# A change to a kernel

A Trainium2 kernel in Tile. Each change is traced through the code before it is run; then its result is given, and at the end why.

## The inputs

From the reference program:

~~~python
D_MODEL = 1024
BATCH = 1
SEQ = 2048
DEPTH = 1
HEAD_DIM = 64
MIX_WIDTH = D_MODEL
FOX_HEADS = (MIX_WIDTH // 2) // HEAD_DIM
SWA_Q_HEADS = (MIX_WIDTH // 2) // HEAD_DIM
SWA_KV_HEADS = 2
SWA_GROUP = SWA_Q_HEADS // SWA_KV_HEADS
WINDOW = 128
Q_BLOCK = 128
ROPE_THETA = 10000.0
RMS_EPS = 1e-6
FOX_W = FOX_HEADS * HEAD_DIM
SWA_W = SWA_Q_HEADS * HEAD_DIM
SWA_KV_W = SWA_KV_HEADS * HEAD_DIM
IN_SIZES = (FOX_W, FOX_W, FOX_W, FOX_HEADS, FOX_W, SWA_W, SWA_KV_W, SWA_KV_W, SWA_W)
IN_WIDTH = FOX_W * 4 + FOX_HEADS + SWA_W * 2 + SWA_KV_W * 2
kernel_name = "hybrid_fox_swa_sink_parallel_heads"
_drawn_inputs = setup_inputs
def setup_inputs(seed: int = 0) -> dict:
    key = jax.random.key(seed)
    ks = jax.random.split(key, 12)
    x = jax.random.normal(ks[0], (BATCH, SEQ, D_MODEL), jnp.float32)
    c = jax.random.normal(ks[1], (BATCH, D_MODEL), jnp.float32)
    positions = jnp.broadcast_to(jnp.arange(SEQ, dtype=jnp.int32)[None, :], (BATCH, SEQ))
    w_ada = jax.random.normal(ks[2], (DEPTH, D_MODEL, 3 * D_MODEL), jnp.float32) * (0.5 * D_MODEL ** -0.5)
    b_ada = jax.random.normal(ks[3], (DEPTH, 3 * D_MODEL), jnp.float32) * 0.02
    g_pre = 1.0 + 0.1 * jax.random.normal(ks[4], (DEPTH, D_MODEL), jnp.float32)
    w_in = jax.random.normal(ks[5], (DEPTH, D_MODEL, IN_WIDTH), jnp.float32) * D_MODEL ** -0.5
    b_fgate = jax.random.uniform(ks[6], (DEPTH, FOX_HEADS), jnp.float32, 1.0, 4.0)
    sinks = jax.random.normal(ks[7], (DEPTH, SWA_Q_HEADS), jnp.float32)
    w_out = jax.random.normal(ks[8], (DEPTH, MIX_WIDTH, D_MODEL), jnp.float32) * MIX_WIDTH ** -0.5
    g_post = 1.0 + 0.1 * jax.random.normal(ks[9], (DEPTH, D_MODEL), jnp.float32)
    return {"x": x, "c": c, "positions": positions, "w_ada": w_ada, "b_ada": b_ada,
            "g_pre": g_pre, "w_in": w_in, "b_fgate": b_fgate, "sinks": sinks,
            "w_out": w_out, "g_post": g_post}
def setup_inputs(seed=0):
    import zlib
    import numpy as np
    out = dict(_drawn_inputs(seed))
    spreads = {}
    factors = {'sinks': 8.0}
    for name, (base, spread) in spreads.items():
        noise = np.random.default_rng([zlib.crc32(name.encode()), seed]).standard_normal(out[name].shape)
        drawn = base * np.exp(spread * noise) if base else spread * noise
        out[name] = __import__('jax').numpy.asarray(drawn.astype(out[name].dtype))
    for name, factor in factors.items():
        out[name] = (out[name] * factor).astype(out[name].dtype)
    return out
~~~

## The kernel

This version passes the check below. Parts that the changes do not touch are left out, as marked.

~~~python
import math
from contextlib import ExitStack
import concourse.bass as bass
import concourse.tile as tile
from concourse import mybir
from concourse.bass_isa import ReduceOp
from concourse.masks import make_identity
from concourse._compat import with_exitstack
F32 = mybir.dt.float32
F32R = mybir.dt.float32r
F16 = mybir.dt.float16
BF16 = mybir.dt.bfloat16
# ... lines 13 to 16 left out
P = 128
S = 2048
D = 1024
KT = D // P
NB = S // P
CH = 512
NCH = S // CH
HALF = 1024
EPS = 1e-6
PS_SCALE = 2.0 ** -25
NEG = -1.0e30
W_AHEAD = 400
EVAC_AHEAD = 1000
ROPE_AHEAD = 300
LIFT = 10.0 * math.log(2.0)
LIFT_A = 3.0 * math.log(2.0)
XA, XB, XC = 2.0 ** 15, 2.0 ** 6, 2.0 ** -5
XM, XR, VW = 66, 69, 129
TWO_PI = 2.0 * math.pi
OFF_QA, OFF_KA, OFF_VA, OFF_FA, OFF_ZA = 0, 512, 1024, 1536, 1544
OFF_QB, OFF_KB, OFF_VB, OFF_ZB = 2056, 2568, 2696, 2824
# ... lines 38 to 54 left out
):
    nc = tc.nc
    V, A, G, PE, SP = nc.vector, nc.scalar, nc.gpsimd, nc.tensor, nc.sync
# ... lines 58 to 60 left out
    PSUM = bass.MemoryType.PSUM
    dram = ctx.enter_context(tc.tile_pool(name="dram", bufs=1, space=DRAM))
    ph1 = ExitStack()
    ps_mm = ph1.enter_context(tc.tile_pool(name="ps_mm", bufs=2, space=PSUM, reuse_waits="tile"))
    ps_s = ph1.enter_context(tc.tile_pool(name="ps_s", bufs=2, space=PSUM, reuse_waits="tile"))
    ps_pv = ph1.enter_context(tc.tile_pool(name="ps_pv", bufs=2, space=PSUM, reuse_waits="tile"))
    const = ctx.enter_context(tc.tile_pool(name="const", bufs=1))
    small = ctx.enter_context(tc.tile_pool(name="small", bufs=4))
    o_d = [dram.tile([CH, D], F32, name=f"o_d{t}") for t in range(NCH)]
    z_d = dram.tile([KT, P, S], F32, name="z_d")
    gg_d = dram.tile([P, D], F32, name="gg_d")
    def sm(n, tag):
        return small.tile([P, n], F32, tag=tag, name=tag)
# ... lines 74 to 77 left out
    def rsqrt_mean(dst, ss, n):
# ... lines 79 to 84 left out
        for it in range(3):
            t = sm(n, "rs_t")
            V.tensor_tensor(t[:], y[:], y[:], op=ALU.mult)
            V.tensor_tensor(t[:], t[:], v[:], op=ALU.mult)
            V.tensor_scalar(t[:], t[:], -0.5, 1.5, op0=ALU.mult, op1=ALU.add)
            y2 = dst if it == 2 else sm(n, "rs_y")
            V.tensor_tensor(y2[:], y[:], t[:], op=ALU.mult)
            y = y2
# ... lines 93 to 100 stand in the diff
    pH = const.tile([P, 1], F32, name="pH")
    Gp = const.tile([P, KT], F32, name="Gp")
    Shp = const.tile([P, KT], F32, name="Shp")
    def load_w(pieces, name, width=P, dst=None, floor=None):
        raw = wpool.tile([P, KT, width], F32, tag=f"wraw{width}", name=f"wr_{name}")
        o = 0
        for col0, n in pieces:
            SP.dma_start(raw[:, :, o:o + n], w_in0[:, col0:col0 + n].rearrange("(k p) n -> p k n", p=P))
            o += n
        with tc.high_priority(offset=W_AHEAD):
# ... lines 111 to 114 left out
            pw = sm(1, "w_pw")
            pow2_floor(pw[:], mx2[:], "w_p2")
            if floor is not None:
                V.tensor_tensor(pw[:], pw[:], floor[:], op=ALU.max)
            sw = sm(1, "w_sw")
            V.reciprocal(sw[:], pw[:])
# ... lines 121 to 127 stand in the diff
    def kappa(pw, name):
        kap = const.tile([P, 1], F32, name=f"kap_{name}")
        V.tensor_scalar(kap[:], pw[:], pH[:], 0.125, op0=ALU.mult, op1=ALU.mult)
        return kap
    ident = const.tile([P, P], F32, name="ident")
    identb = const.tile([P, P], BF16, name="identb")
    identh = const.tile([P, P], F16, name="identh")
    dmaskT = const.tile([P, P], BF16, name="dmaskT")
    lift = const.tile([P, 1], F32, name="lift")
    pfl = const.tile([P, 1], F32, name="pfl")
    csum = const.tile([P, 8, NB], F32, name="csum")
    dmask = const.tile([P, P], BF16, name="dmask")
    bmask = const.tile([P, 2 * P], F32, name="bmask")
    bfg = const.tile([P, 8], F32, name="bfg")
    snk = const.tile([P, 8], F32, name="snk")
    with tc.tile_pool(name="start", bufs=1) as st, tc.tile_pool(name="xin", bufs=7) as xin, \
            tc.tile_pool(name="hst", bufs=3) as hst, tc.tile_pool(name="wad", bufs=2) as wad:
# ... lines 145 to 161 left out
        pt = ps_mm.tile([P, CH], F32, tag="mm", name="pt")
# ... lines 163 to 179 left out
        pm = ps_mm.tile([P, CH], F32, tag="mm", name="pm")
# ... lines 181 to 203 left out
        early = {}
        for ci in range(NCH):
# ... lines 206 to 246 left out
        with tc.high_priority(offset=ROPE_AHEAD):
# ... lines 248 to 301 left out
            pg = ps_mm.tile([P, CH], F32, tag="mm", name="pg")
# ... lines 303 to 318 left out
        pf = ps_mm.tile([P, NB, 2, 8], F32, tag="mm", name="pf")
# ... lines 320 to 337 left out
        pc = ps_mm.tile([P, CH], F32, tag="mm", name="pc")
        PE.matmul(pc[:, 0:P], triu[:], lsf, start=True, stop=True)
        PE.matmul(pc[:, P:2 * P], ones[:], lsf, start=True, stop=True)
        cm = st.tile([P, 2, NB, 8], F32, name="cm")
        V.tensor_copy(cm[:].rearrange("p a t h -> p (a t h)"), pc[:, 0:2 * P])
        tot = st.tile([P, 8], F32, name="tot")
        V.memset(tot[:], 0.0)
# ... lines 345 to 511 stand in the diff
        n = next(n for n in order_ if n not in held)
        order_.remove(n)
        order_.append(n)
# ... lines 515 to 571 stand in the diff
        for col0, n in pieces:
            SP.dma_start(raw[:, :, o:o + n], w_in0[:, col0:col0 + n].rearrange("(k p) n -> p k n", p=P))
            o += n
        wq[key] = [raw]
    def w_max(key):
        mx = sm(1, "w_mx")
        V.tensor_reduce(mx[:], wq[key][0][:], axis=AX.XY, op=ALU.max, apply_absolute_value=True)
# ... lines 579 to 585 stand in the diff
        if floor:
            V.tensor_tensor(pw[:], pw[:], pfl[:], op=ALU.max)
# ... lines 588 to 614 stand in the diff
            if k == 0:
                st_[0] = bank(True)
            whl, ps = wq[key], bk[st_[0]][:]
            for n, (a, b) in enumerate(((0, 0), (0, 1), (1, 0))):
# ... lines 619 to 633 stand in the diff
                SP.dma_start(T[0:64, 2:4, cols_], stg[64:128, :, :])
                SP.dma_start(T[64:128, 1, cols_], stg[0:64, 1, :])
# ... lines 636 to 654 stand in the diff
                cv2 = sm(NB, "a_cv")
                V.scalar_tensor_tensor(cv2[:], lk[:, :, col], -x_, cv[:], op0=ALU.mult, op1=ALU.add)
                cv = cv2
    def key_rows(hd, c_):
        ext_rows(lk[:, 4 * c_:4 * c_ + 4, :], Ts[hd % 2][64:XR, 2, c_ * CH:(c_ + 1) * CH])
    mxt = {}
    def max_units(hd, ci):
        T = Ts[hd % 2]
# ... lines 663 to 689 left out
        us = [lambda u=u, pc=pc: seg(u, pc) for u in range(4) for pc in range(ci + 1)]
        us[-1] = lambda f=us[-1]: (f(), rows())
        return us, ext
    class Step:
        def __init__(self, hd, ci, blocks, first, last):
            self.hd, self.ci, self.first, self.last = hd, ci, first, last
            self.blocks, o = [], 0
            for b in blocks:
                u0 = max(0, b - 4 * ci)
                self.blocks.append((b, u0, o))
                o += CH - u0 * P
            self.w = o
        def scores(self):
            T, ci = Ts[self.hd % 2], self.ci
            self.st = ps_st.tile([P, 2 * CH], F32, tag="st", name="sta")
            for b, u0, o in self.blocks:
                w = CH - u0 * P
                kb_ = slice(b * P, (b + 1) * P)
                qc = slice(ci * CH + u0 * P, (ci + 1) * CH)
                diag = b >= 4 * ci
                PE.matmul(self.st[:, o:o + w], T[:, 3, kb_], T[:, 1, qc], start=True, stop=False)
                PE.matmul(self.st[:, o:o + w], T[0:XR, 2, kb_], T[0:XR, 0, qc], start=False, stop=not diag)
                if diag:
# ... lines 713 to 722 stand in the diff
            hd, ph = self.hd, self.ph
            if self.first:
                self.po_[0] = ps_po.tile([P, 4, 65], F32, tag="po", name="poa")
            po = self.po_[0]
            for n, (b, u0, o) in enumerate(self.blocks):
                for u in range(u0, 4):
                    pq = slice(o + (u - u0) * P, o + (u - u0 + 1) * P)
                    PE.matmul(po[:, u, :], ph[:, 0, pq], vt[:, b, hd, 0:65],
                              start=(self.first and n == 0 and u == 0), stop=False)
                    PE.matmul(po[:, u, 0:64], ph[:, 0, pq], vt[:, b, hd, 65:VW], start=False, stop=False)
                    PE.matmul(po[:, u, :], ph[:, 1, pq], vt[:, b, hd, 0:65], start=False,
                              stop=(self.last and n == len(self.blocks) - 1))
# ... lines 735 to 741 stand in the diff
        po_ = {}
    steps = []
    for hd in range(8):
        for ci in range(NCH):
# ... lines 746 to 764 stand in the diff
            us, ext2 = max_units(hd, ci)
# ... lines 766 to 848 stand in the diff
                steps[s + 1].scores()
            stp_.exp32()
            tick()
            if s:
                steps[s - 1].low()
            for u in todo[:half]:
# ... lines 855 to 874 stand in the diff
        return ctx.enter_context(tc.tile_pool(name=name, bufs=bufs, side=side, reuse_waits="tile"))
    wo = out_pool("wo", 1, "right")
    wor = out_pool("wor", 2, "right")
    oin = out_pool("oin", 2, "left")
# ... lines 879 to 887 left out
    for t in range(NB):
        rows_ = slice(t * P, (t + 1) * P)
# ... lines 890 to 903 left out
        ss = sm(2, "y_ss")
        for n in range(2):
            py = ps_mm.tile([P, CH], F32, tag="mm", name="py")
# ... lines 907 to 921 left out
def kernel(**inputs):
# ... lines 923 to 929 left out
    for name in _INS:
        a = _np.ascontiguousarray(inputs[name])
        arrays[f"in_{name}_dram"] = a
        args.append(nc.dram_tensor(f"in_{name}_dram", a.shape, _mybir.dt.from_np(a.dtype), kind="ExternalInput").ap())
    freq = _np.array([[10000.0 ** (-(j % 32) / 32.0)] for j in range(P)], _np.float32)
    arrays["in_freq_dram"] = freq
    args.append(nc.dram_tensor("in_freq_dram", freq.shape, _mybir.dt.from_np(freq.dtype), kind="ExternalInput").ap())
# ... lines 937 to 943 left out
~~~

## The check

Each version is built for the chip and then run in the instruction-level simulator with its race detector on. The run must end, and the outputs must be finite and agree with the reference within bounds. A version can fail by a data race, a semaphore race, a deadlock, NaN or inf, wrong values, a read of memory that it has not written, or a refusal by the build. The simulator fills memory that was never written with NaN and refuses most reads of bytes that still belong to an earlier tile. Tile gives a tile its slot at its first write; tiles of one tag take their slots in the order in which the code first writes them, while other ready work may be reordered; a deadlock over slots is found when the kernel is built.

## Change 1, to the kernel above

~~~diff
--- before.py
+++ after.py
@@ -93,8 +93,9 @@
     right = ExitStack()
     hpool = right.enter_context(tc.tile_pool(name="hpool", bufs=1, side="right"))
     wpool = right.enter_context(tc.tile_pool(name="wpool", bufs=2, side="right"))
+    wpq = right.enter_context(tc.tile_pool(name="wpq", bufs=1, side="right"))
     swx = ExitStack()
-    swc = swx.enter_context(tc.tile_pool(name="swc", bufs=1, side="right"))
+    swc = swx.enter_context(tc.tile_pool(name="swc", bufs=1))
     hT = [hpool.tile([P, 2, KT, CH], F16, name=f"hT{i}") for i in range(NCH)]
     cosT = swc.tile([P, S], F32, name="cosT")
     sinT = swc.tile([P, S], F32, name="sinT")
@@ -121,7 +122,7 @@
             V.tensor_scalar(sw[:], sw[:], 2.0 ** 14, None, op0=ALU.mult)
             whl = dst
             if dst is None:
-                whl = wpool.tile([P, 2, KT, width], F16, tag=f"whl{width}", name=f"wh_{name}")
+                whl = (wpq if name == "kb" else wpool).tile([P, 2, KT, width], F16, tag=f"whl{width}", name=f"wh_{name}")
             A.activation(whl[:, 0], raw[:], AF.Identity, scale=sw[:])
             V.scalar_tensor_tensor(whl[:, 1], raw[:], sw[:], whl[:, 0], op0=ALU.mult, op1=ALU.subtract)
         return whl, pw
@@ -345,167 +346,10 @@
         for t in range(NB):
             V.tensor_tensor(csum[:, :, t], cm[:, 0, t, :], tot[:], op=ALU.add)
             V.tensor_tensor(tot[:], tot[:], cm[:, 1, t, :], op=ALU.add)
-    att = ExitStack()
-    swa = ExitStack()
-    def att_pool(name, bufs, stack=att):
-        return stack.enter_context(tc.tile_pool(name=name, bufs=bufs, reuse_waits="tile"))
-    op_ = att_pool("op", 2)
-    stp = att_pool("stp", 3)
-    abp = att_pool("abp", 4, swa)
-    kp = att_pool("kp", 5, swa)
-    vp = att_pool("vp", 3, swa)
-    php = att_pool("php", 4, swa)
-    ptp = att_pool("ptp", 3, swa)
-    def project(whl, evac):
-        for ci in range(NCH):
-            ps = ps_mm.tile([P, CH], F32, tag="mm", name="psmm")
-            for k in range(KT):
-                for n, (a, b) in enumerate(((0, 0), (0, 1), (1, 0))):
-                    PE.matmul(ps[:], whl[:, a, k, :], hT[ci][:, b, k, :],
-                              start=(k == 0 and n == 0), stop=(k == KT - 1 and n == 2))
-            with tc.high_priority(offset=EVAC_AHEAD):
-                evac(ci, ps)
-    def split_psum(ps, hi, lo):
-        A.activation(hi, ps, AF.Copy, scale=PS_SCALE)
-        V.scalar_tensor_tensor(lo, ps, PS_SCALE, hi, op0=ALU.mult, op1=ALU.subtract)
-    def stack_q(stg, dst, r0, o):
-        c_ = slice(o, o + CH)
-        SP.dma_start(dst[0:64, :, c_], stg[r0:r0 + 64, :, :])
-        SP.dma_start(dst[64:128, 0, c_], stg[r0:r0 + 64, 1, :])
-        SP.dma_start(dst[64:128, 1, c_], stg[r0:r0 + 64, 0, :])
-    def stack_k(stg, dst, r0, o):
-        SP.dma_start(dst[0:64, o:o + CH], stg[r0:r0 + 64, 0, :])
-        SP.dma_start(dst[64:128, o:o + CH], stg[r0:r0 + 64, 1, :])
-    def project_v(col0, name):
-        whl, pw = early.pop("vb") if name == "vb" else load_w([(col0, P)], name)
-        kap = kappa(pw, name)
-        tiles = []
-        def evac(ci, ps):
-            stg = stp.tile([P, 2, CH], F16, tag="st", name="stv")
-            split_psum(ps[:], stg[:, 0, :], stg[:, 1, :])
-            if ci % 2 == 0:
-                tiles.append(vp.tile([P, 2, 2, 4, P], F16, tag="v", name="vt"))
-            SP.dma_start_transpose(tiles[-1][:, ci % 2].rearrange("p a b c -> p (a b) c"),
-                                   stg[:].rearrange("p a n -> p (a n)"))
-        project(whl, evac)
-        return tiles, kap
-    def v_block(tiles, kb, hl):
-        return tiles[kb // 8][:, (kb // 4) % 2, hl, kb % 4, :]
-    def project_z(col0, kt, name):
-        whl, pw = load_w([(col0, P)], name)
-        cz = const.tile([P, 1], F32, name=f"cz_{name}")
-        V.tensor_scalar(cz[:], pw[:], pH[:], 2.0 ** -29, op0=ALU.mult, op1=ALU.mult)
-        def evac(ci, ps):
-            t = op_.tile([P, CH], F32, tag="tz", name="tz")
-            A.activation(t[:], ps[:], AF.Tanh, scale=cz[:])
-            V.scalar_tensor_tensor(t[:], t[:], 1.0, ps[:], op0=ALU.add, op1=ALU.mult)
-            SP.dma_start(z_d[kt, :, ci * CH:(ci + 1) * CH], t[:])
-        project(whl, evac)
-        return cz
-    with tc.tile_pool(name="swt", bufs=2, reuse_waits="tile") as swt, \
-            tc.tile_pool(name="sws", bufs=4, reuse_waits="tile") as sws:
-        def rope_evac(ci, ps, stg):
-            cols_ = slice(ci * CH, (ci + 1) * CH)
-            qf = swt.tile([P, CH], F32, tag="qf", name="qf")
-            A.activation(qf[:], ps[:], AF.Copy, scale=PS_SCALE)
-            qs = swt.tile([P, CH], F32, tag="qs", name="qs")
-            for r in range(4):
-                SP.dma_start(qs[32 * r:32 * r + 32, :], qf[32 * (r ^ 1):32 * (r ^ 1) + 32, :])
-            V.tensor_tensor(qf[:], qf[:], cosT[:, cols_], op=ALU.mult)
-            G.tensor_tensor(qs[:], qs[:], sinT[:, cols_], op=ALU.mult)
-            V.tensor_tensor(qf[:], qf[:], qs[:], op=ALU.add)
-            A.activation(stg[:, 0, :], qf[:], AF.Copy)
-            V.tensor_tensor(stg[:, 1, :], qf[:], stg[:, 0, :], op=ALU.subtract)
-        wk, pwk = early.pop("kb")
-        kap_k = kappa(pwk, "kb")
-        kst = [[kp.tile([P, HALF], F16, tag="k", name=f"kb{g}") for g in range(2)] for _ in range(2)]
-        def evac_kb(ci, ps):
-            stg = stp.tile([P, 2, CH], F16, tag="st", name="stk")
-            rope_evac(ci, ps, stg)
-            for g in range(2):
-                stack_k(stg, kst[ci // 2][g], 64 * g, (ci % 2) * CH)
-        project(wk, evac_kb)
-        vtl, kap_v = project_v(OFF_VB, "vb")
-        for j in range(4):
-            g = j // 2
-            wq, pwq = load_w([(OFF_QB + j * P, P)], f"qb{j}")
-            ab = {}
-            def evac_qb(ci, ps):
-                stg = stp.tile([P, 2, CH], F16, tag="st", name="stq")
-                rope_evac(ci, ps, stg)
-                for h in range(2):
-                    if ci % 2 == 0:
-                        ab[h, ci // 2] = abp.tile([P, 2, HALF], F16, tag="ab", name="ab")
-                    stack_q(stg, ab[h, ci // 2], 64 * h, (ci % 2) * CH)
-            project(wq, evac_qb)
-            kap_q = kappa(pwq, f"qb{j}")
-            cz = project_z(OFF_ZB + j * P, 4 + j, f"zb{j}")
-            scl = const.tile([P, 1], F32, name=f"scl_b{j}")
-            V.tensor_scalar(scl[:], kap_q[:], kap_k[:], 0.125, op0=ALU.mult, op1=ALU.mult)
-            fac = const.tile([P, 1], F32, name=f"fac_b{j}")
-            V.tensor_tensor(fac[:], kap_v[:], cz[:], op=ALU.mult)
-            for i in range(NB):
-                k0 = max(i - 1, 0)
-                w = (i + 1 - k0) * P
-                nk = w // P
-                moff = 2 * P - w
-                pss = ps_s.tile([P, 2, 2 * P], F32, tag="s", name="pss")
-                sm_ = sws.tile([P, 2, 2 * P], F32, tag="ss", name="sm_")
-                m = sm(2, "b_m")
-                for h in range(2):
-                    q = ab[h, i // 8]
-                    qo = (i % 8) * P
-                    spans = [(k0, i + 1)] if (k0 // 8 == i // 8) else [(k0, i), (i, i + 1)]
-                    for a_, b_ in spans:
-                        kk = kst[a_ // 8][g][:, (a_ % 8) * P:(a_ % 8) * P + (b_ - a_) * P]
-                        for n in range(2):
-                            PE.matmul(pss[:, h, (a_ - k0) * P:(b_ - k0) * P], q[:, n, qo:qo + P], kk,
-                                      start=(n == 0), stop=(n == 1))
-                    V.tensor_tensor_reduce(sm_[:, h, :w], pss[:, h, :w], bmask[:, moff:], scale=1.0, scalar=-3.0e38,
-                                           op0=ALU.add, op1=ALU.max, accum_out=m[:, h:h + 1])
-                snk2 = snk[:, 2 * j:2 * j + 2]
-                ms = sm(2, "b_ms")
-                V.scalar_tensor_tensor(ms[:], m[:], scl[:], snk2, op0=ALU.mult, op1=ALU.max)
-                nb_ = sm(2, "b_nb")
-                V.tensor_scalar(nb_[:], ms[:], -1.0, LIFT, op0=ALU.mult, op1=ALU.add)
-                es = sm(2, "b_es")
-                V.tensor_tensor(es[:], snk2, nb_[:], op=ALU.add)
-                A.activation(es[:], es[:], AF.Exp)
-                ph = php.tile([P, 2 * HALF], F16, tag="ph", name="phb")
-                rs = sm(2, "b_rs")
-                for h in range(2):
-                    A.activation(ph[:, h * w:(h + 1) * w], sm_[:, h, :w], AF.Exp, scale=scl[:], bias=nb_[:, h:h + 1])
-                    A.activation(sm_[:, h, :w], sm_[:, h, :w], AF.Exp, scale=scl[:], bias=nb_[:, h:h + 1],
-                                 accum_out=rs[:, h:h + 1])
-                V.tensor_tensor(ph[:, 2 * w:4 * w].rearrange("p (h k) -> p h k", h=2), sm_[:, :, :w],
-                                ph[:, 0:2 * w].rearrange("p (h k) -> p h k", h=2), op=ALU.subtract)
-                V.tensor_tensor(rs[:], rs[:], es[:], op=ALU.add)
-                rinv = sm(2, "b_ri")
-                V.reciprocal(rinv[:], rs[:])
-                ptt = ptp.tile([P, 16, P], F16, tag="pt", name="ptb")
-                SP.dma_start_transpose(ptt[:, :4 * nk, :], ph[:, :4 * w])
-                po = ps_pv.tile([P, 2, 64], F32, tag="pv", name="pob")
-                for h in range(2):
-                    for b in range(nk):
-                        for n, (pp_, vv) in enumerate(((0, 0), (0, 1), (1, 0))):
-                            PE.matmul(po[:, h, :], ptt[:, (pp_ * 2 + h) * nk + b, :],
-                                      v_block(vtl, k0 + b, vv)[:, 64 * g:64 * g + 64],
-                                      start=(b == 0 and n == 0), stop=(b == nk - 1 and n == 2))
-                on = op_.tile([P, P], F32, tag="on", name="on")
-                for h in range(2):
-                    V.tensor_scalar(on[:, h * 64:(h + 1) * 64], po[:, h, :], rinv[:, h:h + 1], fac[:],
-                                    op0=ALU.mult, op1=ALU.mult)
-                SP.dma_start(o_d[i // 4][(i % 4) * P:(i % 4 + 1) * P, (4 + j) * P:(5 + j) * P], on[:])
-    swx.close()
-    swa.close()
     ph1.close()
-    fox = ExitStack()
-    def fox_pool(name, bufs, **kw):
-        return fox.enter_context(tc.tile_pool(name=name, bufs=bufs, reuse_waits="tile", **kw))
-    ps_bk = fox_pool("ps_bk", 1, space=PSUM)
-    ps_st = fox_pool("ps_st", 2, space=PSUM)
-    ps_po = fox_pool("ps_po", 1, space=PSUM)
-    fxv = fox_pool("fxv", 1, side="right")
+    bkx = ExitStack()
+    ps_bk = bkx.enter_context(tc.tile_pool(name="ps_bk", bufs=1, space=PSUM, reuse_waits="tile"))
+    fxv = right.enter_context(tc.tile_pool(name="fxv", bufs=1, side="right"))
     bk = [ps_bk.tile([P, CH], F32, name=f"bk{n}") for n in range(3)]
     held, order_ = set(), [0, 1, 2]
     def bank(hold=False):
@@ -515,57 +359,20 @@
         if hold:
             held.add(n)
         return n
+    def release(n):
+        held.discard(n)
+        order_.remove(n)
+        order_.append(n)
     late = []
     def after(n, f):
         late.append([n, f])
     def tick():
-        now = [e for e in late if e[0] <= 1]
+        now = [f for n, f in late if n <= 1]
         late[:] = [[n - 1, f] for n, f in late if n > 1]
-        for _, f in now:
+        for f in now:
             f()
-    vt = fxv.tile([P, NB, 8, VW], F16, name="vt")
-    V.memset(vt[:, :, :, 64:65], 1.0)
-    kap_v = []
-    vx = ExitStack()
-    fxw = vx.enter_context(tc.tile_pool(name="fxw", bufs=1, reuse_waits="tile"))
-    whv = fxw.tile([P, 2, KT, 512], F16, name="whv")
-    def value_units(t):
-        st_ = {}
-        def unit(k):
-            if k == 0:
-                st_[0] = bank(True)
-            ci, o = t // 4, (t % 4) * P
-            for n, (a, b) in enumerate(((0, 0), (1, 0), (0, 1))):
-                PE.matmul(bk[st_[0]][:], hT[ci][:, a, k, o:o + P], whv[:, b, k, :],
-                          start=(k == 0 and n == 0), stop=(k == KT - 1 and n == 2))
-            if k == KT - 1:
-                pv8 = bk[st_[0]][:].rearrange("p (h d) -> p h d", h=8)
-                after(1, lambda: A.activation(vt[:, t, :, 0:64], pv8, AF.Copy, scale=PS_SCALE))
-                def lo():
-                    V.scalar_tensor_tensor(vt[:, t, :, 65:VW], pv8, PS_SCALE, vt[:, t, :, 0:64],
-                                           op0=ALU.mult, op1=ALU.subtract)
-                    held.discard(st_[0])
-                after(2, lo)
-        return [lambda k=k: unit(k) for k in range(KT)]
-    lk = fxv.tile([P, NB, XR], F16, name="lk")
-    V.memset(lk[:], 0.0)
-    V.memset(lk[:, :, 66:67], XA)
-    V.memset(lk[:, :, 67:68], XB)
-    lq = [fxv.tile([P, 4, XR], F16, name=f"lq{n}") for n in range(2)]
-    for n in range(2):
-        V.memset(lq[n][:], 0.0)
-        V.memset(lq[n][:, :, 64:65], XA)
-        V.memset(lq[n][:, :, 65:66], XB)
-        V.memset(lq[n][:, :, 68:69], XC)
-    def ext_rows(src, dst):
-        px = bk[bank()][:]
-        for u in range(4):
-            PE.matmul(px[0:XR, u * P:(u + 1) * P], src[:, u, :], identh[:], start=True, stop=True)
-        after(1, lambda: A.activation(dst, px[64:XR, :], AF.Copy))
-    fxq = fox_pool("fxq", 1, side="right")
-    fxz = fox_pool("fxz", 2, side="right")
-    Ts = [fxq.tile([P, 4, S], F16, name=f"T{n}") for n in range(2)]
     wq = {}
+    floors = {}
     def w_load(key, pieces):
         raw = wpool.tile([P, KT, P], F32, tag="wraw128", name=f"wr_{key}")
         o = 0
@@ -579,7 +386,7 @@
         mx2 = sm(1, "w_mx2")
         G.partition_all_reduce(mx2[:], mx[:], channels=P, reduce_op=ReduceOp.max)
         wq[key].append(mx2)
-    def w_split(key, floor, dst=None):
+    def w_split(key, floor):
         raw, mx2 = wq[key]
         pw = sm(1, "w_pw")
         pow2_floor(pw[:], mx2[:], "w_p2")
@@ -588,27 +395,39 @@
         sw = sm(1, "w_sw")
         V.reciprocal(sw[:], pw[:])
         V.tensor_scalar(sw[:], sw[:], 2.0 ** 14, None, op0=ALU.mult)
-        whl = dst
-        if dst is None:
-            whl = (wpool if floor else fxz).tile([P, 2, KT, P], F16, tag="whl128" if floor else "whlz",
-                                                 name=f"wh_{key}")[:]
+        whl = (wpq if key[0] == "q" else wpool).tile([P, 2, KT, P], F16, tag="whl128", name=f"wh_{key}")
         A.activation(whl[:, 0], raw[:], AF.Identity, scale=sw[:])
         V.scalar_tensor_tensor(whl[:, 1], raw[:], sw[:], whl[:, 0], op0=ALU.mult, op1=ALU.subtract)
         wq[key] = whl
         return pw
-    scl, isc, czs, facs = {}, {}, {}, {}
-    def w_split_qk(hd):
-        kap = kappa(w_split(f"qk{hd}", True), f"qk{hd}")
-        scl[hd] = const.tile([P, 1], F32, name=f"scl_a{hd}")
-        V.tensor_scalar(scl[hd][:], kap[:], kap[:], 0.125, op0=ALU.mult, op1=ALU.mult)
-        isc[hd] = const.tile([P, 1], F32, name=f"isc_a{hd}")
-        V.reciprocal(isc[hd][:], scl[hd][:])
-    def w_split_z(j):
-        pw = w_split(f"za{j}", False)
-        czs[j] = const.tile([P, 1], F32, name=f"cz_za{j}")
-        V.tensor_scalar(czs[j][:], pw[:], pH[:], 2.0 ** -29, op0=ALU.mult, op1=ALU.mult)
-        facs[j] = const.tile([P, 1], F32, name=f"fac_a{j}")
-        V.tensor_tensor(facs[j][:], kap_v[j][:], czs[j][:], op=ALU.mult)
+    scl, isc, czs, facs, kaps = {}, {}, {}, {}, {}
+    def col(name):
+        return const.tile([P, 1], F32, name=name)
+    def w_done(key):
+        kind, j = key[:2], key[2:]
+        pw = w_split(key, kind == "qk")
+        if kind == "qk":
+            kap = kappa(pw, key)
+            scl[key] = col(f"scl_{key}")
+            V.tensor_scalar(scl[key][:], kap[:], kap[:], 0.125, op0=ALU.mult, op1=ALU.mult)
+            isc[key] = col(f"isc_{key}")
+            V.reciprocal(isc[key][:], scl[key][:])
+        elif kind == "qb":
+            kap = kappa(pw, key)
+            scl[key] = col(f"scl_{key}")
+            V.tensor_scalar(scl[key][:], kap[:], kaps["kb"][:], 0.125, op0=ALU.mult, op1=ALU.mult)
+        elif kind == "va":
+            kaps[key] = kappa(pw, key)
+        else:
+            czs[key] = col(f"cz_{key}")
+            V.tensor_scalar(czs[key][:], pw[:], pH[:], 2.0 ** -29, op0=ALU.mult, op1=ALU.mult)
+            facs[key] = col(f"fac_{key}")
+            V.tensor_tensor(facs[key][:], kaps["vb" if kind == "zb" else f"va{j}"][:], czs[key][:], op=ALU.mult)
+    def pieces(key):
+        kind, j = key[:2], int(key[2:])
+        if kind == "qk":
+            return [(OFF_QA + j * 64, 64), (OFF_KA + j * 64, 64)]
+        return [({"qb": OFF_QB, "va": OFF_VA, "za": OFF_ZA, "zb": OFF_ZB}[kind] + j * P, P)]
     def proj_units(key, ci, evac):
         st_ = {}
         def unit(k):
@@ -619,15 +438,223 @@
                 PE.matmul(ps, whl[:, a, k, :], hT[ci][:, b, k, :],
                           start=(k == 0 and n == 0), stop=(k == KT - 1 and n == 2))
             if k == KT - 1:
-                evac(ps, lambda: held.discard(st_[0]))
+                evac(ps, lambda: release(st_[0]))
         return [lambda k=k: unit(k) for k in range(KT)]
+    def value_units(key, ci, hi, lo):
+        st_ = {}
+        def unit(n_):
+            if n_ == 0:
+                st_[0] = bank(True)
+            whl, ps = wq[key], bk[st_[0]][:]
+            u = n_ // 2
+            for k in range(4 * (n_ % 2), 4 * (n_ % 2) + 4):
+                for n, (a, b) in enumerate(((0, 0), (1, 0), (0, 1))):
+                    PE.matmul(ps[:, u * P:(u + 1) * P], hT[ci][:, a, k, u * P:(u + 1) * P], whl[:, b, k, :],
+                              start=(k == 0 and n == 0), stop=(k == KT - 1 and n == 2))
+            if n_ == 7:
+                pv4 = ps.rearrange("p (t h d) -> p t h d", t=4, h=2)
+                after(1, lambda: A.activation(hi, pv4, AF.Copy, scale=PS_SCALE))
+                def low():
+                    for h in range(2):
+                        V.scalar_tensor_tensor(lo[:, :, h], pv4[:, :, h], PS_SCALE, hi[:, :, h],
+                                               op0=ALU.mult, op1=ALU.subtract)
+                    release(st_[0])
+                after(2, low)
+        return [lambda n=n: unit(n) for n in range(8)]
+    def evac_z(kt, key, ci):
+        def evac(ps, free):
+            t = op_.tile([P, CH], F32, tag="tz", name="tz")
+            def mul():
+                V.scalar_tensor_tensor(t[:], t[:], 1.0, ps, op0=ALU.add, op1=ALU.mult)
+                free()
+                SP.dma_start(z_d[kt, :, ci * CH:(ci + 1) * CH], t[:])
+            after(1, lambda: A.activation(t[:], ps, AF.Tanh, scale=czs[key][:]))
+            after(2, mul)
+        return evac
+    vt = fxv.tile([P, NB, 8, VW], F16, name="vt")
+    lk = fxv.tile([P, NB, XR], F16, name="lk")
+    lq = [fxv.tile([P, 4, XR], F16, name=f"lq{n}") for n in range(2)]
+    for eng_, ap, val in ((V, vt[:, :, :, 64:65], 1.0), (V, lk[:], 0.0), (V, lk[:, :, 66:67], XA),
+                          (V, lk[:, :, 67:68], XB)):
+        eng_.memset(ap, val)
+    for n in range(2):
+        V.memset(lq[n][:], 0.0)
+        V.memset(lq[n][:, :, 64:65], XA)
+        V.memset(lq[n][:, :, 65:66], XB)
+        V.memset(lq[n][:, :, 68:69], XC)
+    def va_units(j, ci):
+        rows_ = slice(4 * ci, 4 * ci + 4)
+        heads = slice(2 * j, 2 * j + 2)
+        return value_units(f"va{j}", ci, vt[:, rows_, heads, 0:64], vt[:, rows_, heads, 65:VW])
+    swa = ExitStack()
+    def swa_pool(name, bufs, **kw):
+        return swa.enter_context(tc.tile_pool(name=name, bufs=bufs, reuse_waits="tile", **kw))
+    op_ = swa_pool("op", 2)
+    stp = swa_pool("stp", 2)
+    abp = swa_pool("abp", 6)
+    kvp = swa_pool("kvp", 1)
+    swt = swa_pool("swt", 1)
+    sws = swa_pool("sws", 2)
+    php = swa_pool("php", 3)
+    ptp = swa_pool("ptp", 3)
+    ps_s = swa_pool("ps_s", 3, space=PSUM)
+    ps_pv = swa_pool("ps_pv", 2, space=PSUM)
+    kst = [kvp.tile([P, S], F16, name=f"kst{g}") for g in range(2)]
+    vb = kvp.tile([P, NB, 2, P], F16, name="vb")
+    for key in ("kb", "vb"):
+        wq[key], pw = early.pop(key)
+        kaps[key] = kappa(pw, key)
+    def evac_rope(ci, finish):
+        cols_ = slice(ci * CH, (ci + 1) * CH)
+        def evac(ps, free):
+            qf = swt.tile([P, CH], F32, tag="qf", name="qf")
+            qs = swt.tile([P, CH], F32, tag="qs", name="qs")
+            stg = stp.tile([P, 2, CH], F16, tag="st", name="stb")
+            def copy():
+                A.activation(qf[:], ps, AF.Copy, scale=PS_SCALE)
+                free()
+                for r in range(4):
+                    SP.dma_start(qs[32 * r:32 * r + 32, :], qf[32 * (r ^ 1):32 * (r ^ 1) + 32, :])
+            def turn():
+                V.tensor_tensor(qf[:], qf[:], cosT[:, cols_], op=ALU.mult)
+                G.tensor_tensor(qs[:], qs[:], sinT[:, cols_], op=ALU.mult)
+            def low():
+                V.tensor_tensor(stg[:, 1, :], qf[:], stg[:, 0, :], op=ALU.subtract)
+                finish(stg)
+            after(1, copy)
+            after(3, turn)
+            after(4, lambda: V.tensor_tensor(qf[:], qf[:], qs[:], op=ALU.add))
+            after(5, lambda: A.activation(stg[:, 0, :], qf[:], AF.Copy))
+            after(6, low)
+        return evac
+    def kb_units(ci):
+        cols_ = slice(ci * CH, (ci + 1) * CH)
+        def finish(stg):
+            for g in range(2):
+                SP.dma_start(kst[g][0:64, cols_], stg[64 * g:64 * g + 64, 0, :])
+                SP.dma_start(kst[g][64:128, cols_], stg[64 * g:64 * g + 64, 1, :])
+        return proj_units("kb", ci, evac_rope(ci, finish))
+    def vb_units(ci):
+        rows_ = slice(4 * ci, 4 * ci + 4)
+        return value_units("vb", ci, vb[:, rows_, :, 0:64], vb[:, rows_, :, 64:128])
+    ab = {}
+    def qb_units(j, ci):
+        def finish(stg):
+            for h in range(2):
+                q = ab[j, ci, h] = abp.tile([P, 2, CH], F16, tag="ab", name="ab")
+                r = slice(64 * h, 64 * h + 64)
+                SP.dma_start(q[0:64, :, :], stg[r, :, :])
+                SP.dma_start(q[64:128, 0, :], stg[r, 1, :])
+                SP.dma_start(q[64:128, 1, :], stg[r, 0, :])
+        return proj_units(f"qb{j}", ci, evac_rope(ci, finish))
+    class Window:
+        def __init__(self, j, i):
+            self.j, self.i, self.g = j, i, j // 2
+            self.k0 = max(i - 1, 0)
+            self.w = (i + 1 - self.k0) * P
+            self.nk = self.w // P
+        def scores(self):
+            w, i = self.w, self.i
+            self.pss = ps_s.tile([P, 2, 2 * P], F32, tag="s", name="pss")
+            for h in range(2):
+                q = ab[self.j, i // 4, h]
+                qo = (i % 4) * P
+                for n in range(2):
+                    PE.matmul(self.pss[:, h, :w], q[:, n, qo:qo + P], kst[self.g][:, self.k0 * P:(i + 1) * P],
+                              start=(n == 0), stop=(n == 1))
+        def maxima(self):
+            w, moff = self.w, 2 * P - self.w
+            key = f"qb{self.j}"
+            self.sm_ = sws.tile([P, 2, 2 * P], F32, tag="ss", name="sm_")
+            m = sm(2, "b_m")
+            for h in range(2):
+                V.tensor_tensor_reduce(self.sm_[:, h, :w], self.pss[:, h, :w], bmask[:, moff:], scale=1.0,
+                                       scalar=-3.0e38, op0=ALU.add, op1=ALU.max, accum_out=m[:, h:h + 1])
+            snk2 = snk[:, 2 * self.j:2 * self.j + 2]
+            ms = sm(2, "b_ms")
+            V.scalar_tensor_tensor(ms[:], m[:], scl[key][:], snk2, op0=ALU.mult, op1=ALU.max)
+            self.nb = sm(2, "b_nb")
+            V.tensor_scalar(self.nb[:], ms[:], -1.0, LIFT, op0=ALU.mult, op1=ALU.add)
+            self.es = sm(2, "b_es")
+            V.tensor_tensor(self.es[:], snk2, self.nb[:], op=ALU.add)
+        def exps(self):
+            w, key, nb_ = self.w, f"qb{self.j}", self.nb
+            self.ph = php.tile([P, 8 * P], F16, tag="ph", name="phb")
+            self.rs = sm(2, "b_rs")
+            A.activation(self.es[:], self.es[:], AF.Exp)
+            for h in range(2):
+                A.activation(self.ph[:, h * w:(h + 1) * w], self.sm_[:, h, :w], AF.Exp, scale=scl[key][:],
+                             bias=nb_[:, h:h + 1])
+                A.activation(self.sm_[:, h, :w], self.sm_[:, h, :w], AF.Exp, scale=scl[key][:],
+                             bias=nb_[:, h:h + 1], accum_out=self.rs[:, h:h + 1])
+        def low(self):
+            w = self.w
+            V.tensor_tensor(self.ph[:, 2 * w:4 * w].rearrange("p (h k) -> p h k", h=2), self.sm_[:, :, :w],
+                            self.ph[:, 0:2 * w].rearrange("p (h k) -> p h k", h=2), op=ALU.subtract)
+            V.tensor_tensor(self.rs[:], self.rs[:], self.es[:], op=ALU.add)
+            self.rinv = sm(2, "b_ri")
+            V.reciprocal(self.rinv[:], self.rs[:])
+            self.ptt = ptp.tile([P, 8, P], F16, tag="pt", name="ptb")
+            SP.dma_start_transpose(self.ptt[:, :4 * self.nk, :], self.ph[:, :4 * w])
+        def pv(self):
+            nk, j, i = self.nk, self.j, self.i
+            po = ps_pv.tile([P, 2, 64], F32, tag="pv", name="pob")
+            for h in range(2):
+                for b in range(nk):
+                    for n, (pp_, vv) in enumerate(((0, 0), (0, 1), (1, 0))):
+                        PE.matmul(po[:, h, :], self.ptt[:, (pp_ * 2 + h) * nk + b, :],
+                                  vb[:, self.k0 + b, self.g, 64 * vv:64 * vv + 64],
+                                  start=(b == 0 and n == 0), stop=(b == nk - 1 and n == 2))
+            def out_():
+                on = op_.tile([P, P], F32, tag="on", name="on")
+                for h in range(2):
+                    V.tensor_scalar(on[:, h * 64:(h + 1) * 64], po[:, h, :], self.rinv[:, h:h + 1],
+                                    facs[f"zb{j}"][:], op0=ALU.mult, op1=ALU.mult)
+                SP.dma_start(o_d[i // 4][(i % 4) * P:(i % 4 + 1) * P, (4 + j) * P:(5 + j) * P], on[:])
+            after(1, out_)
+    pkeys, punits = [], []
+    def add(key, us):
+        if key not in pkeys and key not in ("kb", "vb"):
+            at = len(punits) - (24 if key[:2] == "za" else 0)
+            events.setdefault(max(at - 26, 0), []).append(lambda: w_load(key, pieces(key)))
+            events.setdefault(max(at - 16, 1), []).append(lambda: w_max(key))
+            events.setdefault(max(at - 8, 2), []).append(lambda: w_done(key))
+        if key not in pkeys:
+            pkeys.append(key)
+        punits.extend(us)
+    events = {}
+    for ci in range(NCH):
+        add("kb", kb_units(ci))
+    for ci in range(NCH):
+        add("vb", vb_units(ci))
+    for ci in range(3):
+        add("qb0", qb_units(0, ci))
+    N_PRO = len(punits)
+    others = []
+    for kind, j in (("zb", 0), ("zb", 1), ("va", 0), ("zb", 2), ("zb", 3), ("va", 1), ("va", 2)):
+        key = f"{kind}{j}"
+        others += [(key, va_units(j, ci) if kind == "va" else proj_units(key, ci, evac_z(4 + j, key, ci)))
+                   for ci in range(NCH)]
+    qbs = [(f"qb{c_ // 4}", qb_units(c_ // 4, c_ % 4)) for c_ in range(3, 16)]
+    n_o = 0
+    for n, (key, us) in enumerate(qbs):
+        add(key, us)
+        lim = 3 * (n + 1) // 2 if n + 1 < len(qbs) else len(others)
+        for key2, us2 in others[n_o:lim]:
+            add(key2, us2)
+        n_o = lim
+    N_SWA = len(punits)
+    for ci in range(NCH):
+        add("va3", va_units(3, ci))
+    N_V3 = len(punits)
     def evac_qk(hd, ci):
-        T, cols_ = Ts[hd % 2], slice(ci * CH, (ci + 1) * CH)
-        def evac(ps, release):
+        cols_ = slice(ci * CH, (ci + 1) * CH)
+        def evac(ps, free):
+            T = Ts[hd % 2]
             stg = stp.tile([P, 2, CH], F16, tag="st", name="stq")
             def lo():
                 V.scalar_tensor_tensor(stg[:, 1, :], ps, PS_SCALE, stg[:, 0, :], op0=ALU.mult, op1=ALU.subtract)
-                release()
+                free()
                 for n in range(2):
                     SP.dma_start(T[0:64, n, cols_], stg[0:64, 0, :])
                 SP.dma_start(T[64:128, 3, cols_], stg[64:128, 0, :])
@@ -636,19 +663,91 @@
             after(1, lambda: A.activation(stg[:, 0, :], ps, AF.Copy, scale=PS_SCALE))
             after(2, lo)
         return evac
-    def evac_z(j, ci):
-        def evac(ps, release):
-            t = op_.tile([P, CH], F32, tag="tz", name="tz")
-            def mul():
-                V.scalar_tensor_tensor(t[:], t[:], 1.0, ps, op0=ALU.add, op1=ALU.mult)
-                release()
-                SP.dma_start(z_d[j, :, ci * CH:(ci + 1) * CH], t[:])
-            after(1, lambda: A.activation(t[:], ps, AF.Tanh, scale=czs[j][:]))
-            after(2, mul)
-        return evac
+    def qk_units(hd, ci):
+        return proj_units(f"qk{hd}", ci, evac_qk(hd, ci))
+    def za_units(hd, n):
+        j, ci = hd // 2, 2 * (hd % 2) + n
+        return proj_units(f"za{j}", ci, evac_z(j, f"za{j}", ci))
+    for ci in range(NCH):
+        add("qk0", qk_units(0, ci))
+    N_QK0 = len(punits)
+    for hd in range(1, 9):
+        for part in range(6):
+            if part in (3, 5):
+                add(f"za{(hd - 1) // 2}", za_units(hd - 1, (part - 3) // 2))
+            elif hd < 8:
+                add(f"qk{hd}", qk_units(hd, (0, 1, 2, 0, 3)[part]))
+    windows = [Window(j, i) for j in range(4) for i in range(NB)]
+    pos = [0]
+    def fill(n, each=None):
+        for _ in range(n):
+            for f in events.pop(pos[0], []):
+                f()
+            punits[pos[0]]()
+            pos[0] += 1
+            if each:
+                each()
+    cnt = [0]
+    def tick3():
+        cnt[0] += 1
+        if cnt[0] % 3 == 0:
+            tick()
+    swa_order = tc.manual_schedule()
+    with swa_order:
+        fill(N_PRO, tick3)
+        for _ in range(7):
+            fill(2)
+            tick()
+        base = pos[0]
+        NW = len(windows)
+        windows[0].scores()
+        after(1, windows[0].maxima)
+        for n, wd in enumerate(windows):
+            goal = base + (N_SWA - base) * (n + 1) // NW
+            todo = goal - pos[0]
+            if n + 1 < NW:
+                windows[n + 1].scores()
+            if n:
+                windows[n - 1].low()
+            tick()
+            wd.exps()
+            fill(todo // 2)
+            if n >= 2:
+                windows[n - 2].pv()
+            tick()
+            fill(todo - todo // 2)
+            if n + 1 < NW:
+                windows[n + 1].maxima()
+        windows[NW - 1].low()
+        tick()
+        fill(8)
+        windows[NW - 2].pv()
+        tick()
+        fill(8)
+        windows[NW - 1].pv()
+        tick()
+        tick()
+    swa.close()
+    swx.close()
+    fox = ExitStack()
+    def fox_pool(name, bufs, **kw):
+        return fox.enter_context(tc.tile_pool(name=name, bufs=bufs, reuse_waits="tile", **kw))
+    ps_st = fox_pool("ps_st", 2, space=PSUM)
+    ps_po = fox_pool("ps_po", 1, space=PSUM)
+    op_ = fox_pool("opa", 2)
+    stp = fox_pool("stpa", 3)
+    fxq = fox_pool("fxq", 1, side="right")
+    fxp = fox_pool("fxp", 2, side="right")
+    fxh = fox_pool("fxh", 4, side="right")
+    def ext_rows(src, dst):
+        px = bk[bank()][:]
+        for u in range(4):
+            PE.matmul(px[0:XR, u * P:(u + 1) * P], src[:, u, :], identh[:], start=True, stop=True)
+        after(1, lambda: A.activation(dst, px[64:XR, :], AF.Copy))
+    Ts = [fxq.tile([P, 4, S], F16, name=f"T{n}") for n in range(2)]
     def key_limbs(hd):
         cv = sm(NB, "a_cv")
-        V.tensor_scalar(cv[:], csum[:, hd, :], isc[hd][:], None, op0=ALU.mult)
+        V.tensor_scalar(cv[:], csum[:, hd, :], isc[f"qk{hd}"][:], None, op0=ALU.mult)
         for col, x_, nx in ((64, XA, True), (65, XB, True), (68, XC, False)):
             V.tensor_scalar(lk[:, :, col], cv[:], 1.0 / x_, None, op0=ALU.mult)
             if nx:
@@ -713,10 +812,10 @@
                     PE.matmul(self.st[:, o:o + P], identb[:], dmaskT[:], start=False, stop=True)
         def exp32(self):
             self.p32 = fxp.tile([P, 2 * CH], F32, tag="p32", name="p32")
-            A.activation(self.p32[:, :self.w], self.st[:, :self.w], AF.Exp, scale=scl[self.hd][:], bias=lift[:])
+            A.activation(self.p32[:, :self.w], self.st[:, :self.w], AF.Exp, scale=scl[f"qk{self.hd}"][:], bias=lift[:])
         def exp16(self):
             self.ph = fxh.tile([P, 2, 2 * CH], F16, tag="ph", name="pha")
-            A.activation(self.ph[:, 0, :self.w], self.st[:, :self.w], AF.Exp, scale=scl[self.hd][:], bias=lift[:])
+            A.activation(self.ph[:, 0, :self.w], self.st[:, :self.w], AF.Exp, scale=scl[f"qk{self.hd}"][:], bias=lift[:])
         def low(self):
             V.tensor_tensor(self.ph[:, 1, :self.w], self.p32[:, :self.w], self.ph[:, 0, :self.w], op=ALU.subtract)
         def pv(self):
@@ -735,7 +834,7 @@
             if self.last:
                 rinv = sm(4, "a_ri")
                 V.reciprocal(rinv[:], po[:, :, 64])
-                V.tensor_scalar(rinv[:], rinv[:], facs[hd // 2][:], None, op0=ALU.mult)
+                V.tensor_scalar(rinv[:], rinv[:], facs[f"za{hd // 2}"][:], None, op0=ALU.mult)
                 on = op_.tile([P, 4, 64], F32, tag="ona", name="ona")
                 V.tensor_tensor(on[:], po[:, :, 0:64], rinv[:].unsqueeze(2).broadcast_to([P, 4, 64]), op=ALU.mult)
                 SP.dma_start(o_d[self.ci][:, hd * 64:(hd + 1) * 64].rearrange("(u p) d -> p u d", p=P), on[:])
@@ -746,19 +845,6 @@
             bl = [[b, b + 1] for b in range(0, 4 * ci + 4, 2)]
             steps += [Step(hd, ci, b, n == 0, n == len(bl) - 1) for n, b in enumerate(bl)]
     NS = len(steps) // 8
-    pj = []
-    for hd in range(8):
-        qk = [proj_units(f"qk{hd}", ci, evac_qk(hd, ci)) for ci in range(NCH)]
-        j, zc0 = hd // 2, 2 * (hd % 2)
-        z = [proj_units(f"za{j}", ci, evac_z(j, ci)) for ci in (zc0, zc0 + 1)]
-        pj.append((qk, z))
-    punits = [u for c_ in pj[0][0] for u in c_]
-    n_pro = len(punits)
-    for hd in range(1, 9):
-        qk = pj[hd][0] if hd < 8 else [[], [], [], []]
-        z = pj[hd - 1][1]
-        for c_ in (qk[0], qk[1], qk[2], z[0], qk[3], z[1]):
-            punits += c_
     munits, ext = [], None
     for hd in range(8):
         for ci in range(NCH):
@@ -766,83 +852,49 @@
             munits += us[:2] + ([ext] if ext else []) + us[2:]
             ext = ext2
     munits.append(ext)
-    M_HEAD = 44
-    def qk_pieces(hd):
-        return [(OFF_QA + hd * 64, 64), (OFF_KA + hd * 64, 64)]
+    M_HEAD, M_LEAD, PV_LAG = 44, 26, 2
     with tc.manual_schedule():
-        w_load("qk0", qk_pieces(0))
-        w_max("qk0")
-        w_split_qk(0)
-        key_limbs(0)
-        for j in range(4):
-            w_load(f"va{j}", [(OFF_VA + j * P, P)])
-            w_max(f"va{j}")
-            kap_v.append(kappa(w_split(f"va{j}", False, whv[:, :, :, j * P:(j + 1) * P]), f"va{j}"))
-        w_load("za0", [(OFF_ZA, P)])
-        w_max("za0")
-        w_split_z(0)
-        w_load("qk1", qk_pieces(1))
-        w_max("qk1")
-        w_split_qk(1)
+        mi = 0
         for n in range(2):
             for c_ in range(NCH):
                 ext_rows(lq[0], Ts[n][64:XR, 0, c_ * CH:(c_ + 1) * CH])
                 tick()
+        fill(N_V3 - pos[0], tick3)
+        fill(8, tick3)
+        key_limbs(0)
         for c_ in range(NCH):
             key_rows(0, c_)
             tick()
-        for pi in range(n_pro):
-            punits[pi]()
-            tick()
-        pi, mi = n_pro, 0
-        M_LEAD = 26
-        vunits = [u for t in range(NB) for u in value_units(t)]
-        for n, u in enumerate(vunits):
-            u()
-            if n >= 12 and n % 3 == 0 and mi < M_LEAD:
+        while pos[0] < N_QK0 or mi < M_LEAD:
+            if pos[0] < N_QK0:
+                fill(1)
+            if mi < M_LEAD and pos[0] >= N_QK0 - 20:
                 munits[mi]()
                 mi += 1
-            tick()
-        assert mi == M_LEAD
+            tick3()
         for _ in range(3):
             tick()
-        vx.close()
-        fxp = fox_pool("fxp", 2, side="right")
-        fxh = fox_pool("fxh", 3, side="right")
         steps[0].scores()
-        p_tot = len(punits) - n_pro
+        p0, p_tot = pos[0], len(punits) - pos[0]
         w_all = sum(s.w for s in steps)
         w_acc = 0
         for s, stp_ in enumerate(steps):
             hd, r = divmod(s, NS)
             w_acc += stp_.w
-            p_goal = n_pro + min(p_tot, int(round(48 * 8 * w_acc / w_all)))
+            npn = p0 + min(p_tot, 48 * 8 * w_acc // w_all) - pos[0]
             m_goal = min(len(munits), M_LEAD + int(round((s + 1) * M_HEAD / NS)))
             todo = []
-            npn, nmn = p_goal - pi, m_goal - mi
+            nmn = m_goal - mi
             a = b = 0
             while a < npn or b < nmn:
                 if b >= nmn or (a < npn and a * nmn <= b * npn):
-                    todo.append(punits[pi + a])
+                    todo.append(lambda: fill(1))
                     a += 1
                 else:
                     todo.append(munits[mi + b])
                     b += 1
-            pi, mi = p_goal, m_goal
+            mi = m_goal
             half = (len(todo) + 1) // 2
-            j = (hd + 1) // 2
-            if r == 2 and hd + 2 < 8:
-                w_load(f"qk{hd + 2}", qk_pieces(hd + 2))
-            if r == 4 and hd % 2 == 1 and hd < 7:
-                w_load(f"za{j}", [(OFF_ZA + j * P, P)])
-            if r == 12 and hd % 2 == 1 and hd < 7:
-                w_max(f"za{j}")
-            if r == 14 and hd % 2 == 1 and hd < 7:
-                w_split_z(j)
-            if r == 13 and hd + 2 < 8:
-                w_max(f"qk{hd + 2}")
-            if r == 16 and hd + 2 < 8:
-                w_split_qk(hd + 2)
             if r == 2 and hd + 1 < 8:
                 key_limbs(hd + 1)
             if s + 1 < len(steps):
@@ -855,20 +907,21 @@
                 u()
             stp_.exp16()
             tick()
-            if s:
-                steps[s - 1].pv()
+            if s >= PV_LAG:
+                steps[s - PV_LAG].pv()
             for u in todo[half:]:
                 u()
             if 3 <= r < 7 and hd + 1 < 8:
                 key_rows(hd + 1, r - 3)
-        assert pi == len(punits) and mi == len(munits)
+        assert pos[0] == len(punits) and mi == len(munits) and not events
         tick()
         tick()
         steps[-1].low()
-        steps[-1].pv()
+        for n in range(PV_LAG, 0, -1):
+            steps[-n].pv()
     fox.close()
+    bkx.close()
     right.close()
-    att.close()
     ps_mm = ctx.enter_context(tc.tile_pool(name="ps_y", bufs=2, space=PSUM, reuse_waits="tile"))
     ps_s = ctx.enter_context(tc.tile_pool(name="ps_o", bufs=2, space=PSUM, reuse_waits="tile"))
     def out_pool(name, bufs, side):
~~~

### Trace

1. Hunks in order.
   - `wpq` (bufs=1, right) is new and `swc` moves to the left side. `kb`'s `whl128` goes to `wpq`.
   - The old sliding-window section goes. `ps_bk` (3 banks) and `fxv` open right after `ph1.close()`.
   - `release` rotates a bank, and `tick` now keeps only the functions.
   - `w_split` sends keys with `key[0] == "q"` to `wpq` and all others to `wpool`, tag `whl128`.
   - `w_done`, `pieces` and class `Window` are new; `value_units`, `evac_z` and the `swa` pools are rewritten.
   - `add` builds `punits` and `events` (load at `at - 26`, max at `at - 16`, split at `at - 8`). `fill` runs an index's events before its unit.
   - The fox part takes units through `fill`, drops the hand-placed loads, and uses `PV_LAG` 2 with `fxh` 4.

2. PSUM. In the window phase `ps_bk` 3 + `ps_s` 3 + `ps_pv` 2 = 8 banks. In the fox phase 3 + `ps_st` 2×2 KiB-pairs (4) + `ps_po` 1 = 8. `ph1` closes first, and `swa.close()` precedes the opening of `ps_st`. The eight banks the Trainium skill gives are filled exactly, so the count fits.

3. `value_units`: does a second `start` in one bank spoil a partial sum? A matmul with `first_mm` clears the bits of its whole bank on the 32-partition quadrants its output touches, here all four. Unit `n_` has u = n_//2, and k runs 0..3 then 4..7, so column group u finishes at odd `n_` before group u+1 issues its start. Cleared bits do not change data, and the bank is held. This closes on `u = n_ // 2`.

4. Bank supply. In the prologue `tick3` ticks every 3 units, so a release two ticks after the last unit comes within 6 units, less than the 8 of a group. In the windows there are 314/64 ≈ 4.9 units and 2 ticks per window. At most two of three banks are held, so `next(...)` finds one.

5. Positions in `punits`.
   - kb 0–31, vb 32–63, qb0 64–87, so `N_PRO` = 88.
   - The 13 remaining qb groups and 28 others give 41×8 = 328, so `N_SWA` = 416.
   - Starts: zb0 96, qb1 104, zb1 152, qb2 184, va0 200, zb2 256, qb3 264, zb3 312, va1 352, va2 384.
   - va3 416–447, qk0 448–479, `N_QK0` = 480, qk1 from 480. za0 is first added at 504, minus 24 = 480.

6. Raw slots (`wraw128`, 2). A key holds one from at-26 to at-8. qk1 and za0 both load at 454, after qk0's split at 440. zb0 (70–88) and qb1 (78–96) overlap as a pair only. qb2 (158–176) and va0 (174–192) also make two. No three keys overlap.

7. `whl128` in `wpq`: one slot for kb, qb0..3 and qk0..7. Is each predecessor's last read issued before the next split?
   - qb0 splits at 56, kb's last unit is 31: fine.
   - qb1 splits at 96, qb0's last unit is 95: fine.
   - qb2 splits at 176, qb1's last group is 168–175: fine.
   - qb3 splits at 256, qb2's last is 248–255: fine.
   - qk0 splits at 440, qb3's last is 335: fine.
   - qk1 has `at` = 480, so `w_done("qk1")` is the event of index 472. qk0's fourth group is units 472–479, all reading `wq["qk0"]`.

   `fill` runs `for f in events.pop(pos[0], [])` before `punits[pos[0]]()`. So `A.activation(whl[:, 0], raw[:], ...)` for qk1 comes before 24 matmuls at index 472, and more up to 479, that still read the slot's present owner. There is no second slot.

   For qk2 the start is 528 and the split 520, while qk1's last group is 512–519: fine. Only the step from qk0 to qk1 lacks the za group in between.

8. Could the engines resolve step 7 by PE running ahead? The code sits in `with tc.manual_schedule():`, in its written order. The ScalarE write of qk1 waits for PE unit 479. The next VectorE line reads `whl[:, 0]`, so VectorE waits too. Both queues are strict FIFO in the Trainium skill.

   Between 472 and 479 the loop issues a max unit each time: pos ≥ 460 and mi < 26, with munit 13 following unit 472. The three banks are then one held by qk0's third group (its `lo` comes two ticks after 471, behind the blocked VectorE line), one held by the fourth group, and one left for everything else.

   A max unit's matmul that takes that bank again needs its previous reading on VectorE or ScalarE, queued behind the blocked lines. PE then stops before 479. `seg` is left out, so its exact bank use is unseen; the first write of qk1's tile stands in the written order before the last reads of the tile it replaces.

9. A second slot question: `ab`, 6 slots, 2 per group. qb0's fourth group ends at unit 95, in the fourth `fill(2)` trip. Ticks in trips 4–7 count 1–4, and window 0 gives the fifth and sixth. `finish` therefore writes the fourth pair during n = 0. The first pair is still read by `scores` of windows 2 and 3, issued at n = 1 and n = 2.

   The SP queue would wait there for PE. PE's scores of windows 1 to 3 precede `pv` of window 0 (n = 2) and need no SP work queued behind the wait, so engine queues alone resolve it. Allocation strictly in written order would not. That is a second place where a first write stands in the written order before the last reads.

10. Read order of T. The lead in pos 456–463 gets four ticks from `key_rows`, which finish qk0's first group. The second group ends at unit 463. cnt stands at 112 at pos 456, so ticks fall at pos 464 and 467, and `lo` with its T copies is issued after munit 7, while munit 4 (first of ci = 1) is issued at pos 464. If `seg` reads the ci = 1 query columns, that is a read before the write. The lines are left out, so this stays possible only.

11. Other new accesses. GpSimd in `turn` and in `w_max` touches SBUF only. VectorE reads PSUM in `maxima` with one PSUM input. `facs["zb0"]` is written at the split at index 88, before window 0's output. `scl["qb0"]` is written at 56. `kaps["va0"]` is written at 192, before `za0` at 472. `stp` and `op_` are rebound before the fox evacuations run, and `evac_qk` looks them up at call time. These hold. SBUF in the window phase is roughly 193 KiB plus constants and small tiles; the total cannot be formed from the printed lines.

12. Ranking. The certain fault is the single `wpq` slot at index 472: a split waits for eight units that follow it, with both evacuating queues stuck behind the split. It is a slot cycle, which the build finds before any value is read, so the possible early T reads of step 10 would not be reached. Step 9 has the same order of first write and last reads. The forecast is a deadlock.

Verdict before the run: it deadlocks (chance of passing: 7 in 100).

### Result

The version deadlocked.

~~~text
DeadlockException: Deadlock detected!
Tile qf_1275 (needed by I-1285, InstActivation from kernel.py::514) is waiting for a slot of tag 'qf' (without tag= or offset=, a tile's tag is its name) of pool 'swt' (bufs=1); all of that tag's slots are held by qf_1241.
If the tiles on a line above must be live at the same time, raise bufs= for their tag or give some of them another tag.
  line 993, in kernel: with _tile.TileContext(nc) as tc:
~~~

## Trying a fix

The message: activation I-1285 must write qf_1275, but the only `qf` slot of `swt` (bufs=1) is held by qf_1241. `copy` writes `qf` at tick 1 after a group; `low` reads it last at tick 6. Successive kb groups end at units 7 and 15, and `tick3` puts their copies at ticks 3 and 6, before the first `low` at 8. The change's deferred chain with `swt` at 1 sets it off. One repair is to end the chain within two ticks of its copy, the closest spacing; `swt` at 2 would cost 4 KiB in a tight total. Three neighbours are mended too: step 7's qk1 split moves to 480, step 9's `ab` gets eight slots paid for by `php` and `ptp`, and step 10's maxima, likely reading unwritten T columns, start after the projections.

~~~diff
--- before.py
+++ after.py
@@ -492,10 +492,10 @@
     op_ = swa_pool("op", 2)
     stp = swa_pool("stp", 2)
-    abp = swa_pool("abp", 6)
+    abp = swa_pool("abp", 8)
     kvp = swa_pool("kvp", 1)
     swt = swa_pool("swt", 1)
     sws = swa_pool("sws", 2)
-    php = swa_pool("php", 3)
-    ptp = swa_pool("ptp", 3)
+    php = swa_pool("php", 2)
+    ptp = swa_pool("ptp", 2)
     ps_s = swa_pool("ps_s", 3, space=PSUM)
     ps_pv = swa_pool("ps_pv", 2, space=PSUM)
@@ -520,11 +520,11 @@
                 G.tensor_tensor(qs[:], qs[:], sinT[:, cols_], op=ALU.mult)
             def low():
+                V.tensor_tensor(qf[:], qf[:], qs[:], op=ALU.add)
+                A.activation(stg[:, 0, :], qf[:], AF.Copy)
                 V.tensor_tensor(stg[:, 1, :], qf[:], stg[:, 0, :], op=ALU.subtract)
                 finish(stg)
             after(1, copy)
-            after(3, turn)
-            after(4, lambda: V.tensor_tensor(qf[:], qf[:], qs[:], op=ALU.add))
-            after(5, lambda: A.activation(stg[:, 0, :], qf[:], AF.Copy))
-            after(6, low)
+            after(2, turn)
+            after(3, low)
         return evac
     def kb_units(ci):
@@ -619,5 +619,5 @@
             events.setdefault(max(at - 26, 0), []).append(lambda: w_load(key, pieces(key)))
             events.setdefault(max(at - 16, 1), []).append(lambda: w_max(key))
-            events.setdefault(max(at - 8, 2), []).append(lambda: w_done(key))
+            events.setdefault(max(at - (0 if key == "qk1" else 8), 2), []).append(lambda: w_done(key))
         if key not in pkeys:
             pkeys.append(key)
@@ -869,8 +869,8 @@
             if pos[0] < N_QK0:
                 fill(1)
-            if mi < M_LEAD and pos[0] >= N_QK0 - 20:
+            if mi < M_LEAD and pos[0] >= N_QK0:
                 munits[mi]()
                 mi += 1
-            tick3()
+            (tick if pos[0] >= N_QK0 else tick3)()
         for _ in range(3):
             tick()
~~~

Copies are now at least two ticks apart, and an earlier group's `low`, queued first, runs before the copy that shares its tick, so one `qf` slot suffices. Eight `ab` slots cover four pairs, and each fifth pair is written after the last scores of the first. Two `php` and `ptp` slots cover their overlaps, and the space total stays the same. The risk left is bank reuse among max units and `ext_rows`, whose `seg` is unprinted. Chance of passing: 66 in 100.

The patched version passed the check.

The run confirms that the patch as a whole passes the check; the patched version was not run on a chip. It cures the `qf` fault. It gives up the spread of the rope's last operations over separate ticks, one slot each of `php` and `ptp`, and the overlap of the lead max units with `qk0`'s last 20 units. The hunks for `qk1`, `ab` and the maxima were not tested alone, and the last rests on the left-out `seg`. The copies were already at least two ticks apart before the patch; what the patch shortens is the chain from a copy to its `low`.

## Why change 1 failed

The rule comes from the check's text, slots at first write, and from the Trainium skill, in-order ScalarE and VectorE queues, here filled in the written order by `tc.manual_schedule()`: a write that takes a slot waits for every read of the tile that holds it, so under a manual schedule none of those reads may stand behind that write in its own queue, or behind work that waits for it. Here the second kb group's copy is issued on ScalarE at tick 6, and the first group's `A.activation(stg[:, 0, :], qf[:], AF.Copy)`, which reads the held `qf`, is issued on ScalarE at tick 7. Before the change, `rope_evac` issued its whole chain in one call and `swt` had two slots, so in the written order no later group's write stood between an earlier group's operations.

On a chip. The build stops while the instructions are being ordered, so no program exists and nothing reaches a chip.

The trace in hindsight. The outcome was reached by a wrong cause: no step tests `swt`, and step 12's "The certain fault is the single `wpq` slot at index 472" is not the one met first.

Step 7's "24 matmuls at index 472" is false: `unit(k)` issues 3 there, and 24 span 472 to 479. Its order of split and last reads holds, and is a likely second cycle.

Step 8 rests partly on the left-out `seg`. Step 10 rests on left-out reads.

The patched version changes the places of steps 7, 9 and 10 together with the `qf` chain. The first build stopped at `qf`, and the only other run had all of them mended, so the results settle none of these doubts.

To carry over. When evacuation is spread over delayed ticks under a manual schedule, for each tag count the ticks from a tile's first write to its last read and compare them with the ticks until the write that takes the same slot again, which with one slot is the next group's, for every pool the delayed closures use and not only for PSUM banks.
